# A change to a kernel

A Trainium2 kernel in raw Bass. Each change is traced through the code before it is run; then its result is given, and at the end why.

## The inputs

From the reference program:

~~~python
D_MODEL = 1024
BATCH = 1
SEQ = 1024
DEPTH = 1
GRID_W = 64
D_CONV = 512
CONV_WIDTH = 31
N_HEADS = 8
HEAD_DIM = 64
D_ATTN = N_HEADS * HEAD_DIM
WIN_H_MAX = 8
WIN_W = 16
N_EXPERTS = 64
TOP_K = 8
N_GROUPS = 8
TOPK_GROUPS = 4
D_EXPERT = 256
D_SHARED = 256
ROUTE_SCALE = 2.5
DISPATCH_BLOCK = 128
EPS = 1e-6
SPLITS = (D_CONV, 2 * D_CONV, 2 * D_CONV + D_ATTN, 2 * D_CONV + 2 * D_ATTN,
          2 * D_CONV + 3 * D_ATTN, 2 * D_CONV + 3 * D_ATTN + D_MODEL)
D_IN = 2 * D_CONV + 3 * D_ATTN + 2 * D_MODEL
kernel_name = 'hybrid_conformer_natten_moe_block'
_drawn_inputs = setup_inputs
def setup_inputs(seed: int = 0) -> dict:
    key = jax.random.key(seed)
    ks = jax.random.split(key, 24)
    L = DEPTH
    f32 = jnp.float32
    def nrm(k, shape, scale):
        return jax.random.normal(k, shape, f32) * scale
    return {
        'x': nrm(ks[0], (BATCH, SEQ, D_MODEL), 1.0),
        'norm_mix_g': 1.0 + nrm(ks[1], (L, D_MODEL), 0.02),
        'w_in': nrm(ks[2], (L, D_MODEL, D_IN), D_MODEL ** -0.5),
        'q_norm_g': 1.0 + nrm(ks[3], (L, HEAD_DIM), 0.02),
        'k_norm_g': 1.0 + nrm(ks[4], (L, HEAD_DIM), 0.02),
        'rpb': nrm(ks[5], (L, N_HEADS, 2 * WIN_H_MAX - 1, 2 * WIN_W - 1), 0.5),
        'conv_dw_w': nrm(ks[6], (L, CONV_WIDTH, 1, D_CONV), CONV_WIDTH ** -0.5),
        'conv_dw_b': nrm(ks[7], (L, D_CONV), 0.02),
        'conv_ln_g': 1.0 + nrm(ks[8], (L, D_CONV), 0.02),
        'conv_ln_b': nrm(ks[9], (L, D_CONV), 0.02),
        'w_conv_out': nrm(ks[10], (L, D_CONV, D_MODEL), D_CONV ** -0.5),
        'w_attn_out': nrm(ks[11], (L, D_ATTN, D_MODEL), D_ATTN ** -0.5),
        'w_o': nrm(ks[12], (L, D_MODEL, D_MODEL), D_MODEL ** -0.5),
        'norm_ffn_g': 1.0 + nrm(ks[13], (L, D_MODEL), 0.02),
        'w_router': nrm(ks[14], (L, D_MODEL, N_EXPERTS), D_MODEL ** -0.5),
        'router_bias': nrm(ks[15], (L, N_EXPERTS), 0.01),
        'w_exp_gate': nrm(ks[16], (L, N_EXPERTS, D_MODEL, D_EXPERT), D_MODEL ** -0.5),
        'w_exp_up': nrm(ks[17], (L, N_EXPERTS, D_MODEL, D_EXPERT), D_MODEL ** -0.5),
        'w_exp_down': nrm(ks[18], (L, N_EXPERTS, D_EXPERT, D_MODEL), D_EXPERT ** -0.5),
        'w_sh_gate': nrm(ks[19], (L, D_MODEL, D_SHARED), D_MODEL ** -0.5),
        'w_sh_up': nrm(ks[20], (L, D_MODEL, D_SHARED), D_MODEL ** -0.5),
        'w_sh_down': nrm(ks[21], (L, D_SHARED, D_MODEL), D_SHARED ** -0.5),
    }
def setup_inputs(seed=0):
    import zlib
    import numpy as np
    out = dict(_drawn_inputs(seed))
    spreads = {}
    factors = {'q_norm_g': 2.783, 'k_norm_g': 2.877}
    for name, (base, spread) in spreads.items():
        noise = np.random.default_rng([zlib.crc32(name.encode()), seed]).standard_normal(out[name].shape)
        drawn = base * np.exp(spread * noise) if base else spread * noise
        out[name] = __import__('jax').numpy.asarray(drawn.astype(out[name].dtype))
    for name, factor in factors.items():
        out[name] = (out[name] * factor).astype(out[name].dtype)
    return out
~~~

## The kernel

This version passes the check below. Parts that the changes do not touch are left out, as marked.

~~~python
from contextlib import ExitStack, nullcontext
import numpy as np
import concourse.bass as bass
from concourse import mybir
P = 128
T = 1024
D = 1024
NT = T // P
KD = D // P
D_CONV = 512
NC = D_CONV // P
TAPS = 31
PAD = TAPS // 2
CPAD = T + 2 * PAD
HEADS = 8
HD = 64
D_ATTN = HEADS * HD
PAIRS = HEADS // 2
GRID_W = 64
ROWS = T // GRID_W
WIN_H = 8
WIN_W = 16
WKEYS = WIN_H * GRID_W
RELH = 2 * WIN_H - 1
RELW = 2 * WIN_W - 1
RPB_PAD = 64
EXP = 64
GROUPS = 8
PER_GROUP = EXP // GROUPS
TOP_K = 8
F = 256
KF = F // P
WEXP = (2 * KD * F) + KF * D
MAXBLK = T * TOP_K // P + EXP
NBUF = 4
ROUTE_SCALE = 2.5
EPS = 1e-6
BIG = 65536.0
NEG = -1e30
ALU = mybir.AluOpType
ACT = mybir.ActivationFunctionType
F32 = mybir.dt.float32
I32 = mybir.dt.int32
BF16 = mybir.dt.bfloat16
SLOTC = 6
AX = mybir.AxisListType.X
C_ID, C_TRI, C_ONE, C_IOTA, C_MASK, C_ROW, C_EPS, C_PID, C_EMPTY, C_BASE = 0, 128, 256, 384, 512, 576, 584, 585, 586, 587
C_END = C_BASE + MAXBLK + 4
S_DW, S_DB, S_LG, S_LB, S_QG, S_KG, S_END = 0, NC * TAPS, NC * TAPS + 4, NC * TAPS + 8, NC * TAPS + 12, NC * TAPS + 13, NC * TAPS + 14
def build(nc, x, w_in, w_conv_out, w_attn_out, w_o, w_router, w_gate, w_up, w_down,
          w_sh_gate, w_sh_up, w_sh_down, mix_g, ffn_g, router_bias, rpb_rev, small, consts, out):
    with ExitStack() as ctx:
        def sb(name, cols, dt=F32):
            return ctx.enter_context(nc.sbuf_tensor(name, [P, cols], dt))
        def sem(name):
            return ctx.enter_context(nc.semaphore(name))
        h2_rows = nc.dram_tensor("h2_rows", [T, D], F32).ap()
        arena = sb("arena", 24704)
        qT = arena[:, 0:4096].rearrange("p (a t) -> p a t", a=PAIRS)
        kT = arena[:, 4096:8192].rearrange("p (a t) -> p a t", a=PAIRS)
        x_first = arena[:, 0:8192].rearrange("p (t d) -> p t d", t=NT)
# ... lines 62 to 66 left out
        conv_u = arena[:, 20608:24704].rearrange("p (c t) -> p c t", c=NC)
        rpb_raw = arena[:, 20608:20608 + PAIRS * RELH * GRID_W]
        h2T = arena[:, 16384:24576].rearrange("p (k t) -> p k t", k=KD)
        hx = sb("hx", 8192)
        hT = hx[:, :].rearrange("p (k t) -> p k t", k=KD)
        x2 = hx[:, :].rearrange("p (t d) -> p t d", t=NT)
        bias_t = sb("bias_t", PAIRS * RELH * GRID_W)
        biasT = bias_t[:, :].rearrange("p (a r c) -> p a r c", a=PAIRS, r=RELH)
        slot_key = bias_t[:, 0:512]
# ... lines 76 to 78 left out
        end_i = bias_t[:, 1352:1416].bitcast(I32)
# ... lines 80 to 84 left out
        hsT2 = [bias_t[:, 2048 + F * i:2048 + F * (i + 1)] for i in range(2)]
        silu2 = [bias_t[:, 2560 + F * i:2560 + F * (i + 1)] for i in range(2)]
        rt = bias_t[:, 3072:3328]
        wring = sb("wring", 8192)
        wchunk = [wring[:, 4096 * i:4096 * (i + 1)] for i in range(2)]
        onehot = [bias_t[:, o:o + NT * P // 2].bitcast(BF16).rearrange("p (t j) -> p t j", t=NT) for o in (512, 3328)]
        y_sb = [wring[:, 2048 + 1024 * i:2048 + 1024 * (i + 1)] for i in range(2)]
        wr_sb = wring[:, 4096 + 2048:4096 + 2048 + 512].rearrange("p (k e) -> p k e", k=KD)
        wshd_sb = wring[:, 4096:4096 + 2048].rearrange("p (k n) -> p k n", k=KF)
        wshgu_sb = wring[:, 0:4096].rearrange("p (g k f) -> p g k f", g=2, k=KD)
        xr_t = sb("xr_t", 2048)
        hr_t = sb("hr_t", 2048)
        xr = [xr_t[:, D * i:D * (i + 1)] for i in range(2)]
        hr = [hr_t[:, D * i:D * (i + 1)] for i in range(2)]
# ... lines 99 to 113 left out
        ps = [ctx.enter_context(nc.psum_tensor(f"ps{i}", [P, 512], F32)) for i in range(8)]
        s = {n: sem(n) for n in """const_in small_in row_in rpb_in x_in0 x_in1 x0_in x1_in x2_in x3_in x4_in x5_in x6_in x7_in w_in0 w_in1 wo_in vo_in misc_in
# ... lines 116 to 121 left out
            xo_done x2_ready h2_out h2_T h2T_evA h2T_evD r_done scores_ready
            sh_done shs_ready shh_ready shT_done shT_ev shd_done acc_ready
            rt_step sel_ready sum_ready cum_done blk_done tab_ready
            oh_step oh_ready idx_done idx_step xg_in0 xg_in1 xT_done xT_evA xT_evD gu_done silu_ready hs_ready
            hsT_done hsT_ev y_done y_evA y_evD y_out to_ready wl0 wl1 w_ready acc_out row_parts weight_ready weight_parts""".split()}
        def gchunk(slot, part, m):
            c = wchunk[slot]
            c = c[:, 0:2 * KD * P].rearrange("p (k n) -> p k n", k=KD) if part == "gate" else c[:, 2 * KD * P:2 * (KD + NC) * P].rearrange("p (k n) -> p k n", k=NC)
            return c[:, :, P * (m % 2):P * (m % 2) + P]
# ... lines 131 to 138 left out
        NPLAIN = len(plain)
        wload = [0, 0]
        chunk_at = []
        for i in range(NPLAIN + KD):
# ... lines 143 to 145 left out
            chunk_at.append((slot, wload[slot]))
        def chunk_used(eng, i):
            if i < NPLAIN:
                name, n = (("ag_done", NC), ("ag_done", 2 * NC), ("qk_done", NT), ("qk_done", 2 * NT), ("v_done", NT))[i]
            else:
                name, n = "m_done", 4 * (i - NPLAIN + 1)
            eng.wait_ge(s[name], n)
        def chunk_here(eng, i):
            eng.wait_ge(s[f"w_in{chunk_at[i][0]}"], chunk_at[i][1])
        def arena_w(e4, part):
            base = e4 * WEXP
            if part == "gu":
                return arena[:, bass.ds(base, 2 * KD * F)].rearrange("p (g k f) -> p g k f", g=2, k=KD)
            return arena[:, bass.ds(base + 2 * KD * F, KF * D)].rearrange("p (k n) -> p k n", k=KF)
        AG_STEPS = [(0, 0), (1, 0), (0, 1), (1, 1), (2, 0), (2, 1), (3, 0), (3, 1)]
        LN_STEP = 10
        scores = [rt[:, EXP * i:EXP * (i + 1)] for i in range(2)]
# ... lines 163 to 184 left out
        def load_plain(sp, i):
            slot = chunk_at[i][0]
            c = wchunk[slot].rearrange("p (k n) -> p k n", k=KD)
            at = 0
            for c0, n in plain[i]:
                sp.dma_start(c[:, :, at:at + n], w_in_k[:, :, c0:c0 + n]).then_inc(s[f"w_in{slot}"], 16)
                at += n
        def load_gates(sp, g):
            i = NPLAIN + g
            chunk_used(sp, i - 2)
            slot = chunk_at[i][0]
            c = wchunk[slot]
            c0 = 2 * P * (g % 4)
            gate0, w_k = ((GB0, ao_k), (GA0, co_k))[g // 4]
            sp.dma_start(c[:, 0:2 * KD * P].rearrange("p (k n) -> p k n", k=KD), w_in_k[:, :, gate0 + c0:gate0 + c0 + 2 * P]).then_inc(s[f"w_in{slot}"], 16)
            sp.dma_start(c[:, 2 * KD * P:2 * (KD + NC) * P].rearrange("p (k n) -> p k n", k=NC), w_k[:, :, c0:c0 + 2 * P]).then_inc(s[f"w_in{slot}"], 16)
        def load_expert(sp, e, buf, par):
            gu = arena_w(buf, "gu")
            for g, w in ((0, w_gate), (1, w_up)):
                sp.dma_start(gu[:, g].rearrange("p k f -> p (k f)"), w[bass.ds(e, 1)].rearrange("e (p k) f -> p (e k f)", k=KD)
                             ).then_inc(s[f"wl{par}"], 16)
            sp.dma_start(arena_w(buf, "dn").rearrange("p k n -> p (k n)"), w_down[bass.ds(e, 1)].rearrange("e (p k) n -> p (e k n)", k=KF)
                         ).then_inc(s[f"wl{par}"], 16)
        def expert_here(sp, e, par):
            if isinstance(e, int):
                v = 48 * (e // 2 + 1)
            else:
                v = 24 * e + (48 if par == 0 else 24)
            sp.wait_ge(s[f"wl{par}"], v)
            sp.sem_inc(s["w_ready"], 1)
        def query_block(pool, r, a):
            for hh in range(2):
                pr = slice(64 * hh, 64 * hh + 64)
                pool.tensor_copy(qblk[a % 2][pr, 64 * hh:64 * hh + 64], qT[pr, a, bass.ds(r * GRID_W, GRID_W)]
                                 ).then_inc(s["qblk_ready"], 1)
        def gather(pool, b, u, last_token):
            if isinstance(b, int):
                pool.wait_ge(s["idx_step"], 3 * b + 3)
                if b >= 2:
                    pool.wait_ge(s["xT_done"], b - 1)
            else:
                steps, turned = pool.to_reg(3 * b + 3), pool.to_reg(b - 1)
                pool.wait_ge(s["h2_out"], 16 * NT)
                pool.wait_ge(s["idx_step"], steps)
                pool.wait_ge(s["xT_done"], turned)
            pool.indirect_dma_start(hr[u % 2], None, h2_rows, bass.IndirectOffsetOnAxis(ap=idx_i[:, u:u + 1], axis=0),
                                    bounds_check=last_token, oob_is_err=False).then_inc(s[f"xg_in{u % 2}"], 16)
        def expert_of(eng, b):
            return eng.value_load(blk_i[0:1, bass.ds(b, 1)], min_val=0, max_val=EXP - 1)
        def window(r):
            if isinstance(r, int):
                return min(max(r - WIN_H // 2, 0), ROWS - WIN_H)
            first = (r > WIN_H // 2) * (r - WIN_H // 2) - (r > ROWS - WIN_H // 2) * (r - (ROWS - WIN_H // 2))
            return first.with_bounds(min_val=0, max_val=ROWS - WIN_H)
        def value_tile(r0):
            return (r0 % 2) * NT + r0 // 2
        def key_start(pe, r):
            return window(r) * GRID_W if isinstance(r, int) else pe.snap(window(r) * GRID_W)
        def value_start(pe, r):
            if isinstance(r, int):
                return value_tile(window(r)) * D_ATTN
            return pe.snap(value_tile(pe.snap(window(r))) * D_ATTN)
        def all_rows(eng, row):
            row(0, first=True)
            with eng.Fori(0, (ROWS - 2) // 2) as q:
                row(q * 2 + 1)
                row(q * 2 + 2)
            row(ROWS - 1, last=True)
        def score(pe, it, a, k0):
            pe.wait_ge(s["qblk_ready"], 2 * it + 2)
            mm = pe.matmul(ps[a][:, :], qblk[a % 2][:, :], kT[:, a, bass.ds(k0, WKEYS)], start=True, stop=True)
            mm.then_inc(s["s_done"], 1)
        def turn_p(pe, it, a):
            pe.wait_ge(s["p_ready"], it + 3)
            pe.wait_ge(s["pT_ev"], it + 1)
            for j in range(4):
                mm = pe.transpose(ps[4 + a % 2][:, P * j:P * j + P], half[4 + a % 2][:, P * j:P * j + P], ident)
            mm.then_inc(s["pT_done"], 1)
        def values(pe, it, a, v0):
            pe.wait_ge(s["pT_ev"], it + 3)
            pe.wait_ge(s["o_ev"], it + 4)
            for j in range(4):
                mm = pe.matmul(ps[6][:, 0:P], half[6 + a % 2][:, P * j:P * j + P],
                               arena[:, bass.ds(v0 + (8192 + j * D_ATTN + a * P), P)], start=(j == 0), stop=(j == 3))
            mm.then_inc(s["o_done"], 1)
        def turn_o(pe, it, a):
            pe.wait_ge(s["o_ev"], it + 5)
            pe.wait_ge(s["oT_ev"], 2 * it + 2)
            pe.transpose(ps[7][:, 0:P], osb[a % 2][:, :], ident).then_inc(s["oT_done"], 1)
        def slots(pe, b, par, e):
            pe.wait_ge(s["oh_ready"], b + 1)
            if not (isinstance(b, int) and b == 0):
                pe.wait_ge(s["idx_step"], 3 * b)
            for t in range(NT):
                mm = pe.matmul(ps[6][:, 256:256 + SLOTC], onehot[par][:, t, :], slot_tab[:, bass.ds(SLOTC * e + SLOTC * EXP * t, SLOTC)],
                               start=(t == 0), stop=(t == NT - 1))
            mm.then_inc(s["idx_done"], 1)
        def turn_x(pe, b, par):
            pe.wait_ge(s[f"xg_in{par}"], 8 * b + (16 if par == 0 else 8))
            if not (isinstance(b, int) and b == 0):
                pe.wait_ge(s["xT_evA"], b)
                pe.wait_ge(s["xT_evD"], b)
            for k in range(KD):
                mm = pe.transpose(ps[k // 4][:, P * (k % 4):P * (k % 4) + P], hr[par][:, k * P:(k + 1) * P], ident)
            mm.then_inc(s["xT_done"], 1)
        def gate_up(pe, b, par, e):
            pe.wait_ge(s["w_ready"], e + 1)
            pe.wait_ge(s["xT_evA"], b + 1)
            pe.wait_ge(s["xT_evD"], b + 1)
            if not (isinstance(b, int) and b == 0):
                pe.wait_ge(s["hs_ready"], b)
            for k in range(KD):
                mm = pe.matmul(ps[2 + par][:, :], xr[par][:, k * P:(k + 1) * P], gu_cols(e, k), start=(k == 0), stop=(k == KD - 1))
            mm.then_inc(s["gu_done"], 1)
        def turn_h(pe, b, par):
            pe.wait_ge(s["hs_ready"], b + 2)
            pe.wait_ge(s["hsT_ev"], b + 1)
            for k in range(KF):
                mm = pe.transpose(ps[7][:, P * k:P * k + P], hs2[par][:, P * k:P * k + P], ident)
            mm.then_inc(s["hsT_done"], 1)
        def down(pe, b, par, e):
            pe.wait_ge(s["hsT_ev"], b + 2)
            pe.wait_ge(s["y_evA"], b + 1)
            pe.wait_ge(s["y_evD"], b + 1)
            for n in range(2):
                for k in range(KF):
                    mm = pe.matmul(ps[4 + n][:, :], hsT2[par][:, P * k:P * k + P], dn_cols(e, k, n), start=(k == 0), stop=(k == KF - 1))
            mm.then_inc(s["y_done"], 1)
        def gu_cols(e, k):
            buf = (e % NBUF) * WEXP
            return arena[:, bass.ds(buf + k * F, KD * F + F)].rearrange("p (a f) -> p a f", f=F)[:, ::KD, :]
        def dn_cols(e, k, n):
            return arena[:, bass.ds((e % NBUF) * WEXP + (2 * KD * F + k * D + 512 * n), 512)]
        def rms_act(act, count, t, src):
            act.activation(hr[t % 2], src, ACT.Square, accum_out=st[:, t:t + 1]).then_inc(s["ssq_ready"], 1)
            act.wait_ge(s["ssq_ready"], count + 1)
            act.activation(st[:, 8 + t:9 + t], st[:, t:t + 1], ACT.Sqrt, bias=eps, scale=1.0 / D).then_inc(s["rms_ready"], 1)
        def hT_act(act, t):
            act.wait_ge(s["h_T"], t + 1)
            act.activation(hT[:, 0:4, P * t:P * t + P], ps[2 * (t % 2)][:, :].rearrange("p (k t) -> p k t", k=4), ACT.Copy).then_inc(s["hT_evA"], 1)
        def copy_pT(act, it, a):
            act.wait_ge(s["pT_done"], it + 3)
            act.wait_ge(s["o_done"], it + 1)
            act.activation(half[6 + a % 2], ps[4 + a % 2][:, :], ACT.Copy).then_inc(s["pT_ev"], 1)
        def copy_xT_act(act, b, par):
            act.wait_ge(s["xT_done"], b + 1)
            if not (isinstance(b, int) and b == 0):
                act.wait_ge(s["gu_done"], b)
            act.activation(xr[par][:, 0:512], ps[0][:, :], ACT.Copy).then_inc(s["xT_evA"], 1)
        def copy_hT(act, b, par):
            act.wait_ge(s["hsT_done"], b + 2)
            act.activation(hsT2[par], ps[7][:, 0:F], ACT.Copy).then_inc(s["hsT_ev"], 1)
        def store_acc(act, j):
            act.wait_ge(s["acc_ready"], 2 * (j + 1))
            act.dma_start(out_t[j], x2[:, j, :]).then_inc(s["acc_out"], 16)
        def all_blocks(eng, nblk, body):
            for u in range(4):
                body(u, u)
            with eng.Fori(1, MAXBLK // 4) as q:
                with eng.If(nblk > q * 4):
                    for u in range(4):
                        body(q * 4 + u, u)
        def silu_act(act, b, par):
            act.wait_ge(s["gu_done"], b + 2)
            if not (isinstance(b, int) and b == 0):
                act.wait_ge(s["hs_ready"], b)
            act.activation(silu2[par], ps[2 + par][:, 0:F], ACT.Silu).then_inc(s["silu_ready"], 1)
# ... lines 352 to 369 left out
        def tap_start(i):
            return min(3 * min(i, 2 * NT) + 5 * min(max(i - 2 * NT, 0), NT) + 4 * max(i - 3 * NT, 0), NC * TAPS)
        def bias_max(dve, it, a, d0):
            dve.wait_ge(s["s_done"], it + 1)
            dve.tensor_tensor(half[a].rearrange("p (r c) -> p r c", r=WIN_H), ps[a][:, :].rearrange("p (r c) -> p r c", r=WIN_H),
                              biasT[:, a, bass.ds(d0, WIN_H), :], ALU.add).then_inc(s["s_biased"], 1)
            dve.wait_ge(s["s_biased"], it + 1)
            dve.tensor_reduce(st[:, 80 + a:81 + a], half[a], AX, ALU.max, negate=True).then_inc(s["negmax_ready"], 1)
        def out_rows(dve, it, a):
            dve.wait_ge(s["p_ready"], it + 3)
            dve.reciprocal(st[:, 96 + a:97 + a], st[:, 88 + a:89 + a]).then_inc(s["rowinv_ready"], 1)
            dve.wait_ge(s["rowinv_ready"], it + 1)
            dve.wait_ge(s["o_done"], it + 3)
            dve.wait_ge(s["oT_done"], it + 1)
            dve.tensor_scalar(osb[a % 2][:, :], ps[6][:, 0:P], st[:, 96 + a:97 + a], None, ALU.mult).then_inc(s["o_ev"], 1)
        def out_cols(dve, it, a, r):
            dve.wait_ge(s["oT_done"], it + 3)
            for hh in range(2):
                pr = slice(64 * hh, 64 * hh + 64)
                dve.tensor_copy(attnT[pr, a, bass.ds(r * GRID_W, GRID_W)], ps[7][pr, 64 * hh:64 * hh + 64]
                                ).then_inc(s["oT_ev"], 1)
# ... lines 391 to 421 left out
            dve.tensor_scalar(weight[t % 2], r_mo, r_inv, ROUTE_SCALE, ALU.mult, ALU.mult).then_inc(s["weight_ready"], 1)
        def one_hot(dve, b, par):
            e = 0 if isinstance(b, int) and b == 0 else expert_of(dve, b)
            keys = slot_key.rearrange("p (t e) -> p e t", t=NT)[:, bass.ds(e, 1), :].rearrange("p e t -> p (e t)")
            dve.tensor_scalar(gcol[par], keys, cst[:, bass.ds(C_BASE + b, 1)], None, ALU.subtract).then_inc(s["oh_step"], 1)
            dve.wait_ge(s["oh_step"], b + 1)
            if not (isinstance(b, int) and b < 2):
                dve.wait_ge(s["idx_done"], b - 1)
            dve.tensor_tensor(onehot[par], gcol[par].unsqueeze(2).to_broadcast([P, NT, P]), iota.unsqueeze(1).to_broadcast([P, NT, P]), ALU.is_equal
                              ).then_inc(s["oh_ready"], 1)
        def slot_rows(dve, b, u):
            dve.wait_ge(s["idx_done"], b + 1)
            if not (isinstance(b, int) and b < 4):
                dve.wait_ge(s["to_ready"], b - 3)
            dve.tensor_reduce(slot_w2[:, :, u], ps[6][:, 256:256 + SLOTC].rearrange("p (a c) -> p a c", a=2), AX, ALU.add).then_inc(s["idx_step"], 1)
            dve.wait_ge(s["idx_step"], 3 * b + 1)
            dve.tensor_scalar(idx_i[:, u:u + 1], slot_w2[:, 0, u:u + 1], BIG, None, ALU.add).then_inc(s["idx_step"], 1)
            dve.tensor_scalar(idx_i[:, 8 + u:9 + u], slot_w2[:, 0, u:u + 1], BIG, cst[:, C_EMPTY:C_EMPTY + 1], ALU.add, ALU.min
                              ).then_inc(s["idx_step"], 1)
        def copy_xT_dve(dve, b, par):
            dve.wait_ge(s["xT_done"], b + 1)
            if not (isinstance(b, int) and b == 0):
                dve.wait_ge(s["gu_done"], b)
            dve.tensor_copy(xr[par][:, 512:1024], ps[1][:, :]).then_inc(s["xT_evD"], 1)
        def weigh(dve, b, u):
            par = u % 2
            dve.wait_ge(s["silu_ready"], b + 1)
            dve.wait_ge(s["idx_step"], 3 * b + 3)
            if not (isinstance(b, int) and b == 0):
                dve.wait_ge(s["hsT_done"], b)
            dve.scalar_tensor_tensor(out=hs2[par].rearrange("p (k q) -> p q k", k=KF), in0=silu2[par].rearrange("p (q k) -> p q k", k=KF),
                                     scalar=slot_w2[:, 1, u:u + 1], in1=ps[2 + par][:, F:2 * F].rearrange("p (q k) -> p q k", k=KF),
                                     op0=ALU.mult, op1=ALU.mult).then_inc(s["hs_ready"], 1)
        block = ctx.enter_context(nc.Block())
        @block.sync
        def _(sp):
            sp.dma_start(x_first[:, 0, :], x_t[0]).then_inc(s["x0_in"], 16)
            sp.dma_start(cst[:, :], consts).then_inc(s["const_in"], 16)
            sp.dma_start(gate_row[:, :], mix_g.partition_broadcast(P)).then_inc(s["row_in"], 16)
            for t in range(1, NT):
                sp.dma_start(x_first[:, t, :], x_t[t]).then_inc(s[f"x{t}_in"], 16)
                if t == 3:
                    load_plain(sp, 0)
            sp.dma_start(sml[:, :], small).then_inc(s["small_in"], 16)
            load_plain(sp, 1)
            for i in range(2, NPLAIN):
                chunk_used(sp, i - 2)
                load_plain(sp, i)
            load_gates(sp, 0)
            sp.wait_ge(s["v_ev"], NT)
            sp.dma_start(v_rows[0:64, NT:2 * NT - 1, :], v_rows[64:128, 0:NT - 1, :]).then_inc(s["vo_in"], 16)
            sp.dma_start(v_rows[64:128, NT:2 * NT - 1, :], v_rows[0:64, 1:NT, :]).then_inc(s["vo_in"], 16)
            load_gates(sp, 1)
            for g in range(2, 6):
                load_gates(sp, g)
            sp.wait_ge(s["m_done"], 2 * KD)
            sp.dma_start(wo_sb, w_o.rearrange("(k p) n -> p k n", p=P)).then_inc(s["wo_in"], 16)
            sp.dma_start(gate_row[:, :], ffn_g.partition_broadcast(P)).then_inc(s["row_in"], 16)
            for g in range(6, 8):
                load_gates(sp, g)
            sp.wait_ge(s["merged_ready"], 2 * KD)
            for t in range(NT):
                if t >= 2:
                    sp.wait_ge(s["x2_ready"], 2 * (t - 1))
                sp.dma_start(xr[t % 2], x_t[t]).then_inc(s[f"x_in{t % 2}"], 16)
                if t == 0:
                    chunk_used(sp, NPLAIN + 7)
                    sp.dma_start(rb_row, router_bias.partition_broadcast(P)).then_inc(s["misc_in"], 16)
                    sp.dma_start(wr_sb, w_router.rearrange("(p k) e -> p k e", k=KD)).then_inc(s["misc_in"], 16)
                    sp.dma_start(wshgu_sb[:, 0], w_sh_gate.rearrange("(p k) f -> p k f", k=KD)).then_inc(s["misc_in"], 16)
                    sp.dma_start(wshgu_sb[:, 1], w_sh_up.rearrange("(p k) f -> p k f", k=KD)).then_inc(s["misc_in"], 16)
                    sp.dma_start(wshd_sb, w_sh_down.rearrange("(p k) n -> p k n", k=KF)).then_inc(s["misc_in"], 16)
            sp.wait_ge(s["xo_done"], 2 * NT)
            for e in range(NBUF):
                if e == 2:
                    sp.wait_ge(s["sh_done"], NT)
                load_expert(sp, e, e, e % 2)
                if e:
                    expert_here(sp, e - 1, (e - 1) % 2)
            sp.wait_ge(s["tab_ready"], 3)
            with sp.Fori(0, EXP // NBUF - 1) as q:
                for j in range(NBUF):
                    last = sp.value_load(end_i[0:1, bass.ds(q * NBUF + j, 1)], min_val=0, max_val=MAXBLK)
                    sp.wait_ge(s["y_done"], last)
                    load_expert(sp, q * NBUF + (NBUF + j), j, j % 2)
                    expert_here(sp, q * NBUF + (NBUF + j - 1), (j - 1) % 2)
            expert_here(sp, EXP - 1, 1)
        @block.gpsimd
        def _(pool):
            for c in range(NC):
# ... lines 512 to 548 left out
                pool.tensor_copy(tab[:, :, :, i], row_less_big.unsqueeze(2).to_broadcast([P, NT, EXP])).then_inc(s["row_parts"], 1)
# ... lines 550 to 552 left out
                    pool.tensor_tensor(row_less_big, row_less_big, tab[:, :, 0, i], ALU.subtract).then_inc(s["row_parts"], 1)
# ... lines 554 to 561 left out
                    pool.tensor_copy(tab[:, t, :, 3 + i], w).then_inc(s["weight_parts"], 1)
# ... lines 563 to 565 left out
                        pool.tensor_tensor(w, w, tab[:, t, :, 3 + i], ALU.subtract).then_inc(s["weight_parts"], 1)
# ... lines 567 to 575 left out
            def body(b, u):
                gather(pool, b + 3, (u + 3) % 4, last_token)
                copied, before, named = pool.to_reg(b + 2), pool.to_reg(16 * b), pool.to_reg(b + 1)
                pool.wait_ge(s["acc_out"], 16 * (NT + 1))
                if not (isinstance(b, int) and b == 0):
                    pool.wait_ge(s["y_out"], before)
                pool.tensor_copy(to_i[:, 0:1], idx_i[:, 8 + u:9 + u]).then_inc(s["to_ready"], 1)
                pool.wait_ge(s["acc_out"], 16 * (NT + 1))
                pool.wait_ge(s["to_ready"], named)
                pool.wait_ge(s["y_evA"], copied)
                pool.wait_ge(s["y_evD"], copied)
                pool.indirect_dma_start(out, bass.IndirectOffsetOnAxis(ap=to_i[:, 0:1], axis=0),
                                        y_sb[u % 2], None, bounds_check=last_row, oob_is_err=True, compute_op=ALU.add
                                        ).then_inc(s["y_out"], 16)
# ... lines 590 to 592 left out
        def _(pe):
# ... lines 594 to 621 left out
            def value_rows(t):
                if t >= 2:
                    pe.wait_ge(s["v_ev"], t - 1)
                for k in range(KD):
                    mm = pe.matmul(ps[4 + t % 2][:, :], hT[:, k, P * t:P * t + P], wchunk[0][:, 512 * k:512 * k + 512],
                                   start=(k == 0), stop=(k == KD - 1))
                mm.then_inc(s["v_done"], 1)
# ... lines 629 to 791 left out
            pe.sem_inc(s["gu_done"], 1)
            pe.sem_inc(s["hsT_done"], 1)
            nblk = pe.value_load(end_i[0:1, EXP - 1:EXP], min_val=0, max_val=MAXBLK)
            turn_x(pe, 0, 0)
            pe.wait_ge(s["acc_ready"], 2 * NT)
            gate_up(pe, 0, 0, 0)
            turn_x(pe, 1, 1)
            turn_h(pe, 0, 0)
            gate_up(pe, 1, 1, expert_of(pe, 1))
            def body(b, u):
                slots(pe, b + 3, (u + 1) % 2, expert_of(pe, b + 3))
                turn_x(pe, b + 2, u % 2)
                down(pe, b, u % 2, expert_of(pe, b))
                turn_h(pe, b + 1, (u + 1) % 2)
                gate_up(pe, b + 2, u % 2, expert_of(pe, b + 2))
            all_blocks(pe, nblk, body)
        @block.scalar
        def _(act):
            act.wait_ge(s["const_in"], 16)
            def rms(t):
                act.wait_ge(s[f"x{t}_in"], 16)
                if t >= 2:
                    act.wait_ge(s["h_T"], t - 1)
                rms_act(act, t, t, x_first[:, t, :])
            def sigmoid(it):
                act.wait_ge(s["ag_done"], it + 1)
                if it >= 2:
                    act.wait_ge(s["u_ready"], it - 1)
                act.activation(half[it % 2], ps[5 + 2 * (it % 2)][:, :], ACT.Sigmoid).then_inc(s["sig_ready"], 1)
# ... lines 821 to 871 left out
            def squares(n):
                if n:
                    act.wait_ge(s["var_done"], 1)
                for c in range(NC):
                    act.wait_ge(s["cen_ready"], n * NC + c + 1)
                    act.activation(half[2 + c], conv_u[:, c, 512 * n:512 * n + 512], ACT.Square).then_inc(s["csq_ready"], 1)
            def deviation(n):
                act.wait_ge(s["var_done"], n + 1)
                if n:
                    act.wait_ge(s["lrstd_ready"], 1)
                act.activation(half[6], ps[6 + n][:, :], ACT.Sqrt, bias=eps, scale=1.0 / D_CONV).then_inc(s["sd_ready"], 1)
            def conv_silu(n):
                for c in range(NC):
                    act.wait_ge(s["un_ready"], n * NC + c + 1)
                    act.activation(conv_u[:, c, 512 * n:512 * n + 512], conv_u[:, c, 512 * n:512 * n + 512], ACT.Silu,
                                   scale=sml[:, S_LG + c:S_LG + c + 1], bias=sml[:, S_LB + c:S_LB + c + 1]).then_inc(s["uT_ready"], 1)
# ... lines 888 to 921 left out
            for i in range(NT + 1):
# ... lines 923 to 927 left out
                if i >= 1:
                    j = i - 1
                    act.wait_ge(s["shT_done"], j + 1)
                    if j >= 2:
                        act.wait_ge(s["shd_done"], 2 * (j - 1))
                    act.activation(hsT2[j % 2], ps[7][:, 0:F], ACT.Copy).then_inc(s["shT_ev"], 1)
                if i >= 2:
                    store_acc(act, i - 2)
            store_acc(act, NT - 1)
            act.dma_start(out_t[NT], x2[:, 0, :]).then_inc(s["acc_out"], 16)
            act.wait_ge(s["tab_ready"], 3)
            nblk = act.value_load(end_i[0:1, EXP - 1:EXP], min_val=0, max_val=MAXBLK)
            act.sem_inc(s["hsT_ev"], 1)
            act.sem_inc(s["y_evA"], 1)
            copy_xT_act(act, 0, 0)
            silu_act(act, 0, 0)
            copy_xT_act(act, 1, 1)
            copy_hT(act, 0, 0)
            def body(b, u):
                silu_act(act, b + 1, (u + 1) % 2)
                copy_xT_act(act, b + 2, u % 2)
                act.wait_ge(s["y_done"], b + 1)
                if not (isinstance(b, int) and b < 2):
                    act.wait_ge(s["y_out"], 16 * b - 16)
                act.activation(y_sb[u % 2][:, 0:512], ps[4][:, :], ACT.Copy).then_inc(s["y_evA"], 1)
                copy_hT(act, b + 1, (u + 1) % 2)
            all_blocks(act, nblk, body)
        @block.vector
        def _(dve):
            def norm(t):
                norm_rows(dve, t, t, x_first[:, t, :], t >= 2 and ("h_T", t - 1), hr[t % 2])
            def copy_hT_dve(j):
                dve.wait_ge(s["h_T"], j + 1)
                dve.tensor_copy(hT[:, 4:8, P * j:P * j + P], ps[2 * (j % 2) + 1][:, :].rearrange("p (k t) -> p k t", k=4)).then_inc(s["hT_evD"], 1)
            def glu(it):
                c, n = AG_STEPS[it]
                dve.wait_ge(s["sig_ready"], it + 1)
                dve.tensor_tensor(conv_in[:, c, PAD + 512 * n:PAD + 512 * n + 512], ps[4 + 2 * (it % 2)][:, :],
                                  half[it % 2], ALU.mult).then_inc(s["u_ready"], 1)
# ... lines 967 to 1020 left out
            def center(n):
                dve.wait_ge(s["mu_done"], n + 1)
                for c in range(NC):
                    u = conv_u[:, c, 512 * n:512 * n + 512]
                    dve.scalar_tensor_tensor(out=u, in0=ps[4 + n][:, :], scalar=-1.0 / D_CONV, in1=u, op0=ALU.mult, op1=ALU.add).then_inc(s["cen_ready"], 1)
# ... lines 1026 to 1056 left out
            def step(ins):
                count[0] += 1
                ins.then_inc(s["rt_step"], 1)
                dve.wait_ge(s["rt_step"], count[0])
# ... lines 1061 to 1097 left out
            def block_table():
                dve.wait_ge(s["blk_done"], 1)
                dve.tensor_copy(blk_i[0:1, 0:MAXBLK], ps[5][0:1, P:P + MAXBLK]).then_inc(s["tab_ready"], 1)
                dve.wait_ge(s["tab_ready"], 3)
# ... lines 1102 to 1127 left out
            nblk = dve.value_load(end_i[0:1, EXP - 1:EXP], min_val=0, max_val=MAXBLK)
            dve.sem_inc(s["hs_ready"], 1)
            dve.sem_inc(s["y_evD"], 1)
            copy_xT_dve(dve, 0, 0)
            weigh(dve, 0, 0)
            copy_xT_dve(dve, 1, 1)
            def body(b, u):
                weigh(dve, b + 1, (u + 1) % 4)
                slot_rows(dve, b + 3, (u + 3) % 4)
                copy_xT_dve(dve, b + 2, u % 2)
                one_hot(dve, b + 4, u % 2)
                dve.wait_ge(s["y_done"], b + 1)
                if not (isinstance(b, int) and b < 2):
                    dve.wait_ge(s["y_out"], 16 * b - 16)
                dve.tensor_copy(y_sb[u % 2][:, 512:1024], ps[5][:, :]).then_inc(s["y_evD"], 1)
            all_blocks(dve, nblk, body)
def _constants():
    p = np.arange(P)
    c = np.zeros((P, C_END), np.float32)
    c[:, C_ID:C_ID + P] = np.eye(P)
    c[:, C_TRI:C_TRI + P] = p[:, None] < p[None, :]
    c[:, C_ONE:C_ONE + P] = 1.0
    c[:, C_IOTA:C_IOTA + P] = p[None, :]
    q = p % GRID_W
    start = np.clip(q - WIN_W // 2, 0, GRID_W - WIN_W)
    col = np.arange(GRID_W)[None, :]
    c[:, C_MASK:C_MASK + GRID_W] = (col >= start[:, None]) & (col < start[:, None] + WIN_W)
    t = np.arange(NT)[None, :]
    c[:, C_ROW:C_ROW + NT] = P * t + p[:, None] - BIG
    c[:, C_EMPTY] = T + p
    c[:, C_EPS] = EPS
    c[:, C_PID] = p
    c[:, C_BASE:C_BASE + MAXBLK + 4] = P * np.arange(MAXBLK + 4)[None, :]
    return c
def kernel(x, norm_mix_g, w_in, q_norm_g, k_norm_g, rpb, conv_dw_w, conv_dw_b, conv_ln_g, conv_ln_b, w_conv_out,
# ... lines 1163 to 1165 left out
    def chan(v):
        return np.asarray(v).reshape(NC, P, -1).transpose(1, 0, 2).reshape(P, -1)
    small = np.concatenate([chan(np.asarray(conv_dw_w)[0, :, 0, :].T), chan(conv_dw_b[0]), chan(conv_ln_g[0]), chan(conv_ln_b[0]),
                            np.tile(np.asarray(q_norm_g)[0], 2)[:, None], np.tile(np.asarray(k_norm_g)[0], 2)[:, None]], axis=1)
# ... lines 1170 to 1180 left out
    args = [nc.dram_tensor(k, v.shape, mybir.dt.from_np(v.dtype), kind="ExternalInput").ap() for k, v in arrays.items()]
    out = nc.dram_tensor("out", (T + P, D), F32, kind="ExternalOutput").ap()
# ... lines 1183 to 1186 left out
~~~

## The check

Each version is built for the chip and then run in the instruction-level simulator with its race detector on. The run must end, and the outputs must be finite and agree with the reference within bounds. A version can fail by a data race, a semaphore race, a deadlock, NaN or inf, wrong values, a read of memory that it has not written, or a refusal by the build. The simulator fills memory that was never written with NaN and refuses most reads of bytes that still belong to an earlier tile.

## Change 1, to the kernel above

~~~diff
--- before.py
+++ after.py
@@ -25,14 +25,18 @@
 RELW = 2 * WIN_W - 1
 RPB_PAD = 64
 EXP = 64
+ARENA = 24704
 GROUPS = 8
 PER_GROUP = EXP // GROUPS
 TOP_K = 8
 F = 256
 KF = F // P
-WEXP = (2 * KD * F) + KF * D
+GU = 2 * KD * F
+DN = KF * D
+HALF_GU = GU // 2
 MAXBLK = T * TOP_K // P + EXP
-NBUF = 4
+NGU = 2
+NDN = 4
 ROUTE_SCALE = 2.5
 EPS = 1e-6
 BIG = 65536.0
@@ -42,6 +46,7 @@
 F32 = mybir.dt.float32
 I32 = mybir.dt.int32
 BF16 = mybir.dt.bfloat16
+F32R = mybir.dt.float32r
 SLOTC = 6
 AX = mybir.AxisListType.X
 C_ID, C_TRI, C_ONE, C_IOTA, C_MASK, C_ROW, C_EPS, C_PID, C_EMPTY, C_BASE = 0, 128, 256, 384, 512, 576, 584, 585, 586, 587
@@ -55,7 +60,9 @@
         def sem(name):
             return ctx.enter_context(nc.semaphore(name))
         h2_rows = nc.dram_tensor("h2_rows", [T, D], F32).ap()
-        arena = sb("arena", 24704)
+        main_at = nc.sbuf_base
+        main = sb("main", ARENA + 8192 + 2048)
+        arena = main[:, 0:ARENA]
         qT = arena[:, 0:4096].rearrange("p (a t) -> p a t", a=PAIRS)
         kT = arena[:, 4096:8192].rearrange("p (a t) -> p a t", a=PAIRS)
         x_first = arena[:, 0:8192].rearrange("p (t d) -> p t d", t=NT)
@@ -67,9 +74,15 @@
         conv_u = arena[:, 20608:24704].rearrange("p (c t) -> p c t", c=NC)
         rpb_raw = arena[:, 20608:20608 + PAIRS * RELH * GRID_W]
         h2T = arena[:, 16384:24576].rearrange("p (k t) -> p k t", k=KD)
-        hx = sb("hx", 8192)
-        hT = hx[:, :].rearrange("p (k t) -> p k t", k=KD)
-        x2 = hx[:, :].rearrange("p (t d) -> p t d", t=NT)
+        hx = main[:, ARENA:ARENA + 8192]
+        hT = hx.rearrange("p (k t) -> p k t", k=KD)
+        x2 = hx.rearrange("p (t d) -> p t d", t=NT)
+        xr_t = main[:, ARENA + 8192:ARENA + 8192 + 2048]
+        raw_gu = main[:, 0:NGU * GU]
+        raw_dn = main[:, NGU * GU:NGU * GU + NDN * DN]
+        PARTS = NGU * GU + NDN * DN
+        w_lo = nc.alloc_sbuf_tensor_at("w_lo", [P, 2 * GU], F32R, offset=main_at + 4 * PARTS)
+        w_hi = nc.alloc_sbuf_tensor_at("w_hi", [P, 2 * GU], F32R, offset=main_at + 4 * (PARTS + 2 * GU))
         bias_t = sb("bias_t", PAIRS * RELH * GRID_W)
         biasT = bias_t[:, :].rearrange("p (a r c) -> p a r c", a=PAIRS, r=RELH)
         slot_key = bias_t[:, 0:512]
@@ -85,14 +98,16 @@
         hsT2 = [bias_t[:, 2048 + F * i:2048 + F * (i + 1)] for i in range(2)]
         silu2 = [bias_t[:, 2560 + F * i:2560 + F * (i + 1)] for i in range(2)]
         rt = bias_t[:, 3072:3328]
+        wring_at = nc.sbuf_base
         wring = sb("wring", 8192)
+        x_hi = nc.alloc_sbuf_tensor_at("x_hi", [P, 2 * D], F32R, offset=wring_at + 4 * 4096)
+        x_lo = nc.alloc_sbuf_tensor_at("x_lo", [P, 2 * D], F32R, offset=wring_at + 4 * 6144)
         wchunk = [wring[:, 4096 * i:4096 * (i + 1)] for i in range(2)]
         onehot = [bias_t[:, o:o + NT * P // 2].bitcast(BF16).rearrange("p (t j) -> p t j", t=NT) for o in (512, 3328)]
         y_sb = [wring[:, 2048 + 1024 * i:2048 + 1024 * (i + 1)] for i in range(2)]
         wr_sb = wring[:, 4096 + 2048:4096 + 2048 + 512].rearrange("p (k e) -> p k e", k=KD)
         wshd_sb = wring[:, 4096:4096 + 2048].rearrange("p (k n) -> p k n", k=KF)
         wshgu_sb = wring[:, 0:4096].rearrange("p (g k f) -> p g k f", g=2, k=KD)
-        xr_t = sb("xr_t", 2048)
         hr_t = sb("hr_t", 2048)
         xr = [xr_t[:, D * i:D * (i + 1)] for i in range(2)]
         hr = [hr_t[:, D * i:D * (i + 1)] for i in range(2)]
@@ -122,8 +137,8 @@
             xo_done x2_ready h2_out h2_T h2T_evA h2T_evD r_done scores_ready
             sh_done shs_ready shh_ready shT_done shT_ev shd_done acc_ready
             rt_step sel_ready sum_ready cum_done blk_done tab_ready
-            oh_step oh_ready idx_done idx_step xg_in0 xg_in1 xT_done xT_evA xT_evD gu_done silu_ready hs_ready
-            hsT_done hsT_ev y_done y_evA y_evD y_out to_ready wl0 wl1 w_ready acc_out row_parts weight_ready weight_parts""".split()}
+            oh_step oh_ready idx_done idx_step xg_in0 xg_in1 xT_done xT_hi xT_lo gu_done silu_ready hs_ready
+            hsT_done hsT_ev y_done y_evA y_evD y_out to_ready gl0 gl1 dl0 dl1 gu_here dn_here w_hi_ready w_lo_ready acc_out row_parts weight_ready weight_parts""".split()}
         def gchunk(slot, part, m):
             c = wchunk[slot]
             c = c[:, 0:2 * KD * P].rearrange("p (k n) -> p k n", k=KD) if part == "gate" else c[:, 2 * KD * P:2 * (KD + NC) * P].rearrange("p (k n) -> p k n", k=NC)
@@ -152,11 +167,6 @@
             eng.wait_ge(s[name], n)
         def chunk_here(eng, i):
             eng.wait_ge(s[f"w_in{chunk_at[i][0]}"], chunk_at[i][1])
-        def arena_w(e4, part):
-            base = e4 * WEXP
-            if part == "gu":
-                return arena[:, bass.ds(base, 2 * KD * F)].rearrange("p (g k f) -> p g k f", g=2, k=KD)
-            return arena[:, bass.ds(base + 2 * KD * F, KF * D)].rearrange("p (k n) -> p k n", k=KF)
         AG_STEPS = [(0, 0), (1, 0), (0, 1), (1, 1), (2, 0), (2, 1), (3, 0), (3, 1)]
         LN_STEP = 10
         scores = [rt[:, EXP * i:EXP * (i + 1)] for i in range(2)]
@@ -198,20 +208,21 @@
             gate0, w_k = ((GB0, ao_k), (GA0, co_k))[g // 4]
             sp.dma_start(c[:, 0:2 * KD * P].rearrange("p (k n) -> p k n", k=KD), w_in_k[:, :, gate0 + c0:gate0 + c0 + 2 * P]).then_inc(s[f"w_in{slot}"], 16)
             sp.dma_start(c[:, 2 * KD * P:2 * (KD + NC) * P].rearrange("p (k n) -> p k n", k=NC), w_k[:, :, c0:c0 + 2 * P]).then_inc(s[f"w_in{slot}"], 16)
-        def load_expert(sp, e, buf, par):
-            gu = arena_w(buf, "gu")
+        def load_gu(sp, e, par):
+            gu = raw_gu[:, GU * par:GU * (par + 1)].rearrange("p (g k f) -> p g k f", g=2, k=KD)
             for g, w in ((0, w_gate), (1, w_up)):
                 sp.dma_start(gu[:, g].rearrange("p k f -> p (k f)"), w[bass.ds(e, 1)].rearrange("e (p k) f -> p (e k f)", k=KD)
-                             ).then_inc(s[f"wl{par}"], 16)
-            sp.dma_start(arena_w(buf, "dn").rearrange("p k n -> p (k n)"), w_down[bass.ds(e, 1)].rearrange("e (p k) n -> p (e k n)", k=KF)
-                         ).then_inc(s[f"wl{par}"], 16)
-        def expert_here(sp, e, par):
+                             ).then_inc(s[f"gl{par}"], 16)
+        def load_dn(sp, e, j):
+            sp.dma_start(raw_dn[:, DN * j:DN * (j + 1)], w_down[bass.ds(e, 1)].rearrange("e (p k) n -> p (e k n)", k=KF)
+                         ).then_inc(s[f"dl{j % 2}"], 16)
+        def here(sp, name, per, e, par):
             if isinstance(e, int):
-                v = 48 * (e // 2 + 1)
+                v = 16 * per * (e // 2 + 1)
             else:
-                v = 24 * e + (48 if par == 0 else 24)
-            sp.wait_ge(s[f"wl{par}"], v)
-            sp.sem_inc(s["w_ready"], 1)
+                v = 8 * per * e + (16 * per if par == 0 else 8 * per)
+            sp.wait_ge(s[("gl" if name == "gu_here" else "dl") + str(par)], v)
+            sp.sem_inc(s[name], 1)
         def query_block(pool, r, a):
             for hh in range(2):
                 pr = slice(64 * hh, 64 * hh + 64)
@@ -282,19 +293,21 @@
         def turn_x(pe, b, par):
             pe.wait_ge(s[f"xg_in{par}"], 8 * b + (16 if par == 0 else 8))
             if not (isinstance(b, int) and b == 0):
-                pe.wait_ge(s["xT_evA"], b)
-                pe.wait_ge(s["xT_evD"], b)
+                pe.wait_ge(s["xT_lo"], 2 * b)
             for k in range(KD):
                 mm = pe.transpose(ps[k // 4][:, P * (k % 4):P * (k % 4) + P], hr[par][:, k * P:(k + 1) * P], ident)
             mm.then_inc(s["xT_done"], 1)
         def gate_up(pe, b, par, e):
-            pe.wait_ge(s["w_ready"], e + 1)
-            pe.wait_ge(s["xT_evA"], b + 1)
-            pe.wait_ge(s["xT_evD"], b + 1)
+            pe.wait_ge(s["w_hi_ready"], 2 * e + 2)
+            pe.wait_ge(s["w_lo_ready"], 2 * e + 2)
+            pe.wait_ge(s["xT_hi"], 2 * b + 2)
+            pe.wait_ge(s["xT_lo"], 2 * b + 2)
             if not (isinstance(b, int) and b == 0):
                 pe.wait_ge(s["hs_ready"], b)
             for k in range(KD):
-                mm = pe.matmul(ps[2 + par][:, :], xr[par][:, k * P:(k + 1) * P], gu_cols(e, k), start=(k == 0), stop=(k == KD - 1))
+                cols = slice(D * par + P * k, D * par + P * k + P)
+                for i, (xp, wp) in enumerate(((x_hi, w_hi), (x_hi, w_lo), (x_lo, w_hi))):
+                    mm = pe.matmul(ps[2 + par][:, :], xp[:, cols], gu_cols(wp, e, k), start=(k == 0 and i == 0), stop=(k == KD - 1 and i == 2))
             mm.then_inc(s["gu_done"], 1)
         def turn_h(pe, b, par):
             pe.wait_ge(s["hs_ready"], b + 2)
@@ -303,6 +316,7 @@
                 mm = pe.transpose(ps[7][:, P * k:P * k + P], hs2[par][:, P * k:P * k + P], ident)
             mm.then_inc(s["hsT_done"], 1)
         def down(pe, b, par, e):
+            pe.wait_ge(s["dn_here"], e + 1)
             pe.wait_ge(s["hsT_ev"], b + 2)
             pe.wait_ge(s["y_evA"], b + 1)
             pe.wait_ge(s["y_evD"], b + 1)
@@ -310,11 +324,28 @@
                 for k in range(KF):
                     mm = pe.matmul(ps[4 + n][:, :], hsT2[par][:, P * k:P * k + P], dn_cols(e, k, n), start=(k == 0), stop=(k == KF - 1))
             mm.then_inc(s["y_done"], 1)
-        def gu_cols(e, k):
-            buf = (e % NBUF) * WEXP
-            return arena[:, bass.ds(buf + k * F, KD * F + F)].rearrange("p (a f) -> p a f", f=F)[:, ::KD, :]
+        def gu_cols(w, e, k):
+            return w[:, bass.ds((e % 2) * GU + k * F, KD * F + F)].rearrange("p (a f) -> p a f", f=F)[:, ::KD, :]
         def dn_cols(e, k, n):
-            return arena[:, bass.ds((e % NBUF) * WEXP + (2 * KD * F + k * D + 512 * n), 512)]
+            return raw_dn[:, bass.ds((e % NDN) * DN + (k * D + 512 * n), 512)]
+        def first_block(eng, b, e, e_before, split):
+            if isinstance(b, int) and b == 0:
+                split(eng, b, e)
+            else:
+                with eng.If(e > e_before):
+                    split(eng, b, e)
+        def split_hi(act, b, e):
+            act.wait_ge(s["gu_here"], e + 1)
+            if not (isinstance(b, int) and b == 0):
+                act.wait_ge(s["gu_done"], b)
+            for j in range(2):
+                act.activation(w_hi[:, bass.ds((e % 2) * GU + j * HALF_GU, HALF_GU)], raw_gu[:, bass.ds((e % NGU) * GU + j * HALF_GU, HALF_GU)],
+                               ACT.Copy).then_inc(s["w_hi_ready"], 1)
+        def split_lo(dve, b, e):
+            for j in range(2):
+                dve.wait_ge(s["w_hi_ready"], 2 * e + (1 + j))
+                dve.tensor_tensor(w_lo[:, bass.ds((e % 2) * GU + j * HALF_GU, HALF_GU)], raw_gu[:, bass.ds((e % NGU) * GU + j * HALF_GU, HALF_GU)],
+                                  w_hi[:, bass.ds((e % 2) * GU + j * HALF_GU, HALF_GU)], ALU.subtract).then_inc(s["w_lo_ready"], 1)
         def rms_act(act, count, t, src):
             act.activation(hr[t % 2], src, ACT.Square, accum_out=st[:, t:t + 1]).then_inc(s["ssq_ready"], 1)
             act.wait_ge(s["ssq_ready"], count + 1)
@@ -330,7 +361,8 @@
             act.wait_ge(s["xT_done"], b + 1)
             if not (isinstance(b, int) and b == 0):
                 act.wait_ge(s["gu_done"], b)
-            act.activation(xr[par][:, 0:512], ps[0][:, :], ACT.Copy).then_inc(s["xT_evA"], 1)
+            for j in range(2):
+                act.activation(x_hi[:, D * par + 512 * j:D * par + 512 * j + 512], ps[j][:, :], ACT.Copy).then_inc(s["xT_hi"], 1)
         def copy_hT(act, b, par):
             act.wait_ge(s["hsT_done"], b + 2)
             act.activation(hsT2[par], ps[7][:, 0:F], ACT.Copy).then_inc(s["hsT_ev"], 1)
@@ -439,10 +471,10 @@
             dve.tensor_scalar(idx_i[:, 8 + u:9 + u], slot_w2[:, 0, u:u + 1], BIG, cst[:, C_EMPTY:C_EMPTY + 1], ALU.add, ALU.min
                               ).then_inc(s["idx_step"], 1)
         def copy_xT_dve(dve, b, par):
-            dve.wait_ge(s["xT_done"], b + 1)
-            if not (isinstance(b, int) and b == 0):
-                dve.wait_ge(s["gu_done"], b)
-            dve.tensor_copy(xr[par][:, 512:1024], ps[1][:, :]).then_inc(s["xT_evD"], 1)
+            for j in range(2):
+                dve.wait_ge(s["xT_hi"], 2 * b + (1 + j))
+                dve.tensor_tensor(x_lo[:, D * par + 512 * j:D * par + 512 * j + 512], ps[j][:, :],
+                                  x_hi[:, D * par + 512 * j:D * par + 512 * j + 512], ALU.subtract).then_inc(s["xT_lo"], 1)
         def weigh(dve, b, u):
             par = u % 2
             dve.wait_ge(s["silu_ready"], b + 1)
@@ -492,20 +524,30 @@
                     sp.dma_start(wshgu_sb[:, 1], w_sh_up.rearrange("(p k) f -> p k f", k=KD)).then_inc(s["misc_in"], 16)
                     sp.dma_start(wshd_sb, w_sh_down.rearrange("(p k) n -> p k n", k=KF)).then_inc(s["misc_in"], 16)
             sp.wait_ge(s["xo_done"], 2 * NT)
-            for e in range(NBUF):
-                if e == 2:
-                    sp.wait_ge(s["sh_done"], NT)
-                load_expert(sp, e, e, e % 2)
-                if e:
-                    expert_here(sp, e - 1, (e - 1) % 2)
+            for e in range(NGU):
+                load_gu(sp, e, e)
+            for e in range(NDN):
+                load_dn(sp, e, e)
+            for e in range(NGU):
+                here(sp, "gu_here", 2, e, e)
+            for e in range(NDN - 1):
+                here(sp, "dn_here", 1, e, e % 2)
             sp.wait_ge(s["tab_ready"], 3)
-            with sp.Fori(0, EXP // NBUF - 1) as q:
-                for j in range(NBUF):
-                    last = sp.value_load(end_i[0:1, bass.ds(q * NBUF + j, 1)], min_val=0, max_val=MAXBLK)
+            for e in range(2, 4):
+                sp.wait_ge(s["w_lo_ready"], 2 * e - 2)
+                load_gu(sp, e, e % 2)
+                here(sp, "gu_here", 2, e, e % 2)
+            with sp.Fori(0, EXP // NDN - 1) as q:
+                for j in range(NDN):
+                    e = q * NDN + (NDN + j)
+                    sp.wait_ge(s["w_lo_ready"], 2 * e - 2)
+                    load_gu(sp, e, j % 2)
+                    last = sp.value_load(end_i[0:1, bass.ds(q * NDN + j, 1)], min_val=0, max_val=MAXBLK)
                     sp.wait_ge(s["y_done"], last)
-                    load_expert(sp, q * NBUF + (NBUF + j), j, j % 2)
-                    expert_here(sp, q * NBUF + (NBUF + j - 1), (j - 1) % 2)
-            expert_here(sp, EXP - 1, 1)
+                    load_dn(sp, e, j)
+                    here(sp, "gu_here", 2, e, j % 2)
+                    here(sp, "dn_here", 1, q * NDN + (NDN + j - 1), (j - 1) % 2)
+            here(sp, "dn_here", 1, EXP - 1, 1)
         @block.gpsimd
         def _(pool):
             for c in range(NC):
@@ -794,8 +836,8 @@
             nblk = pe.value_load(end_i[0:1, EXP - 1:EXP], min_val=0, max_val=MAXBLK)
             turn_x(pe, 0, 0)
             pe.wait_ge(s["acc_ready"], 2 * NT)
+            turn_x(pe, 1, 1)
             gate_up(pe, 0, 0, 0)
-            turn_x(pe, 1, 1)
             turn_h(pe, 0, 0)
             gate_up(pe, 1, 1, expert_of(pe, 1))
             def body(b, u):
@@ -939,13 +981,19 @@
             nblk = act.value_load(end_i[0:1, EXP - 1:EXP], min_val=0, max_val=MAXBLK)
             act.sem_inc(s["hsT_ev"], 1)
             act.sem_inc(s["y_evA"], 1)
+            act.wait_ge(s["acc_out"], 16 * (NT + 1))
+            first_block(act, 0, 0, None, split_hi)
             copy_xT_act(act, 0, 0)
+            e1 = expert_of(act, 1)
+            first_block(act, 1, e1, 0, split_hi)
+            copy_xT_act(act, 1, 1)
             silu_act(act, 0, 0)
-            copy_xT_act(act, 1, 1)
             copy_hT(act, 0, 0)
+            first_block(act, 2, expert_of(act, 2), e1, split_hi)
             def body(b, u):
                 silu_act(act, b + 1, (u + 1) % 2)
                 copy_xT_act(act, b + 2, u % 2)
+                first_block(act, b + 3, expert_of(act, b + 3), expert_of(act, b + 2), split_hi)
                 act.wait_ge(s["y_done"], b + 1)
                 if not (isinstance(b, int) and b < 2):
                     act.wait_ge(s["y_out"], 16 * b - 16)
@@ -1128,9 +1176,13 @@
             nblk = dve.value_load(end_i[0:1, EXP - 1:EXP], min_val=0, max_val=MAXBLK)
             dve.sem_inc(s["hs_ready"], 1)
             dve.sem_inc(s["y_evD"], 1)
+            first_block(dve, 0, 0, None, split_lo)
             copy_xT_dve(dve, 0, 0)
+            e1 = expert_of(dve, 1)
+            first_block(dve, 1, e1, 0, split_lo)
+            copy_xT_dve(dve, 1, 1)
             weigh(dve, 0, 0)
-            copy_xT_dve(dve, 1, 1)
+            first_block(dve, 2, expert_of(dve, 2), e1, split_lo)
             def body(b, u):
                 weigh(dve, b + 1, (u + 1) % 4)
                 slot_rows(dve, b + 3, (u + 3) % 4)
@@ -1140,6 +1192,7 @@
                 if not (isinstance(b, int) and b < 2):
                     dve.wait_ge(s["y_out"], 16 * b - 16)
                 dve.tensor_copy(y_sb[u % 2][:, 512:1024], ps[5][:, :]).then_inc(s["y_evD"], 1)
+                first_block(dve, b + 3, expert_of(dve, b + 3), expert_of(dve, b + 2), split_lo)
             all_blocks(dve, nblk, body)
 def _constants():
     p = np.arange(P)
~~~

### Trace

1. The hunks, in order.
- Constants: GU = 2·8·256 = 4096, DN = 2·1024 = 2048, HALF_GU = 2048, NGU = 2, NDN = 4, plus F32R.
- `main` has 24704+8192+2048 = 34944 columns and holds arena, hx and xr_t. `raw_gu`, `raw_dn`, `w_lo` and `w_hi` lie over it.
- `x_hi` and `x_lo` lie over wring 4096..8192.
- Semaphores: xT_evA/xT_evD become xT_hi/xT_lo. wl0/wl1/w_ready become gl0/gl1, dl0/dl1, gu_here, dn_here, w_hi_ready and w_lo_ready.
- `arena_w` goes. `load_expert` splits into `load_gu` and `load_dn`, and `expert_here` becomes `here`.
- `turn_x`, `gate_up`, `down`, `gu_cols` and `dn_cols` change; gate/up becomes three F32R products. `first_block`, `split_hi` and `split_lo` are new.
- `copy_xT_act` and `copy_xT_dve` write high and low parts.
- The sync stream is reordered, the PE, ACT and DVE prologues change, and so do the ACT and DVE bodies.

2. Layout. raw_gu is 0..8192 and raw_dn is 8192..16384. w_lo is 16384..24576 and w_hi is 24576..32768. hx is 24704..32896, so w_hi lies on x2, and w_lo lies exactly on h2T. xr_t starts at 32896, beyond both. No column total grows, since xr_t and hx only moved.

3. Does `split_hi` overwrite x2 before it is stored? ACT first executes `act.wait_ge(s["acc_out"], 16 * (NT + 1))`. That is 144, all nine stores, so the full count is required. The stores also follow `acc_ready`, hence the shared matmuls that used h2T. `split_lo` waits for w_hi_ready, so w_lo is behind the same wait. wshd_sb and wr_sb, under x_hi and x_lo, had their uses before it too. That wait closes these overlays for the printed readers.

4. Down weights 2 and 3 occupy 12288..16384 and now load without `sh_done`. h2T begins at 16384, so `sp.wait_ge(s["xo_done"], 2 * NT)` covers the earlier printed contents. Other aliases in left-out lines cannot be settled here.

5. Operands. ACT writes w_hi and x_hi as F32R. DVE writes the F32R residuals. In `copy_xT_dve` only one tensor input is PSUM, within the Trainium skill's PSUM rule for VectorE. Each output is 512 columns, one bank. `gu_cols` at k = 7 spans 1792..4096 inside its slot, and `::KD` picks rows 0 and 8, gate and up. The 24 products run from `start=(k == 0 and i == 0)` to the last i == 2, one accumulation group.

6. PSUM sharing in the x copy. DVE reads ps[0] after xT_hi reaches 2b+1, while ACT may read ps[1], a different bank. DVE reads ps[1] after 2b+2. `turn_x(b)` waits for xT_lo ≥ 2b, so both banks have been read. Block 1 waits for 2, given by block 0. x_hi's reuse waits for gu_done ≥ b; with the initial increment that means gate_up(b−2) finished, the prior user of that parity.

7. Weight split reuse. At the first block b of expert e, `act.wait_ge(s["gu_done"], b)` covers gate_up through b−2. With one or more blocks for expert e−1, the last block of e−2 is at most b−2. Expert 2 reuses slot 0 only then. For raw_gu, sync waits for w_lo_ready ≥ 2e−2: 2 for expert 2, 4 for expert 3, 6 for expert 4. Expert e−2 contributes exactly through that value, and its low split follows its high split. If an expert had no block the counts would fall short; the table code is partly left out, so no such fault is claimed.

8. Is there a cycle between splitting and down? For e = 4, sync needs expert 2 split. dn_here already covers 0..2, and DVE's split in body b2−3 needs only down(b2−3), expert 1 or lower. For e = 5, dn_here covers 0..3. In general w_lo_ready for e−2 needs down weights of e−3 at most, with e−2 announced. `load_dn` then waits for end[e−4]. ACT's split ahead of that down needs at most expert e−2, and gu_here already covers e−1. The last trip, e = 63, has the same offsets, and the trailing `here` announces down 63. No cycle appears.

9. Prologue: PE does turn_x(0), turn_x(1), gate_up(0). ACT does split 0, copy 0, optional split 1, copy 1, silu 0. DVE mirrors it. Block 1's split needs gu_done ≥ 1, the initial increment. Block 2's split needs 2, after gate_up(0). These waits are satisfiable.

10. Gate/up arrival counts. gl0 receives two DMAs for expert 0, total 32, and `here` waits for 32. Expert 2 issues only after that wait, then 64. In the loop e = 4 gives 16·4+32 = 96, and e = 5 gives 16·5+16 = 96. One expert at a time is outstanding per gl semaphore, and the target is its entire total. This counting is sound.

11. Down arrival counts. `for e in range(NDN): load_dn(sp, e, e)` issues all four, with `.then_inc(s[f"dl{j % 2}"], 16)`. dl0 serves experts 0 and 2; dl1 serves 1 and 3. No wait lies between these issues. Afterwards `here(sp, "dn_here", 1, 0, 0)` computes v = 16·1·(0+1) = 16 and waits for dl0 ≥ 16, while up to 32 increments are due from two transfers. Expert 1 similarly waits for dl1 ≥ 16 with expert 3 in flight.

12. Can queue order protect that threshold? The Trainium skill's DMA page says completion is not FIFO per issuing engine, and that two in-flight DMAs sharing a semaphore can meet an earlier threshold through the later one's increments. Eight engines of load 0 and eight of load 2 can make 16 while expert 0 is incomplete. The gu waits between do not observe dl0 or dl1, and the loads they count were issued before the down loads, so they close nothing.

13. What did the removed code have? It loaded 0, loaded 1, waited for 0 at wl0 = 48, loaded 2, waited for 1 at wl1 = 48, then loaded 3. Expert 2 was issued before the wait for 1, but on the other parity; expert 3 followed that wait. Each parity had one expert outstanding. The new batch loses exactly that separation.

14. Does the race continue in the loop? `here` for down 2 waits for dl0 ≥ 32, all of loads 0 and 2. Load 4 follows it. The wait for down 3 is dl1 ≥ 32, all of 1 and 3, while load 4 uses dl0. Later trips are separated; only the waits for experts 0 and 1 are ambiguous.

15. Ranking. The ambiguous dl0 wait exists on every run, whichever increments arrive first. Its consequence, `down` reading a partly landed raw_dn, depends on arrival order and comes after the wait. The forecast is a semaphore race at the first down-weight announcement. The remaining uncertainty is whether the detector treats transfers issued from one queue as ordered.

Verdict before the run: it fails with a semaphore race (chance of passing: 12 in 100).

### Result

The version was refused by the build.

~~~text
AssertionError: SBUF tensor w_lo_49 offset=82017 not aligned to 32
  line 1236, in kernel: build(nc, *args, out)
  line 84, in build: w_lo = nc.alloc_sbuf_tensor_at("w_lo", [P, 2 * GU], F32R, offset=main_at + 4 * PARTS)
~~~

## Trying a fix

The message refuses w_lo at offset 82017, which is no multiple of 32. PARTS is 2·4096 + 4·2048 = 16384, so 4 * PARTS is 65536 and main_at was 16481. The line `main_at = nc.sbuf_base` records the odd allocation mark before `sb("main", ...)`; main itself presumably starts at the next multiple of 32, 16512. A repair must supply that start, so that w_lo and w_hi are aligned and also match main's columns. Rounding the base cures all offsets built on it; rounding one offset would not. The same unrounded reading stands at `wring_at`, under x_hi and x_lo, and is rounded too. Step 11 already found the fault that the build error hides: loads 2 and 3 must follow the waits for loads 0 and 1.

~~~diff
--- before.py
+++ after.py
@@ -61,5 +61,5 @@
             return ctx.enter_context(nc.semaphore(name))
         h2_rows = nc.dram_tensor("h2_rows", [T, D], F32).ap()
-        main_at = nc.sbuf_base
+        main_at = (nc.sbuf_base + 31) // 32 * 32
         main = sb("main", ARENA + 8192 + 2048)
         arena = main[:, 0:ARENA]
@@ -99,5 +99,5 @@
         silu2 = [bias_t[:, 2560 + F * i:2560 + F * (i + 1)] for i in range(2)]
         rt = bias_t[:, 3072:3328]
-        wring_at = nc.sbuf_base
+        wring_at = (nc.sbuf_base + 31) // 32 * 32
         wring = sb("wring", 8192)
         x_hi = nc.alloc_sbuf_tensor_at("x_hi", [P, 2 * D], F32R, offset=wring_at + 4 * 4096)
@@ -528,8 +528,10 @@
                 load_gu(sp, e, e)
             for e in range(NDN):
+                if e >= 2:
+                    here(sp, "dn_here", 1, e - 2, e % 2)
                 load_dn(sp, e, e)
             for e in range(NGU):
                 here(sp, "gu_here", 2, e, e)
-            for e in range(NDN - 1):
+            for e in range(2, NDN - 1):
                 here(sp, "dn_here", 1, e, e % 2)
             sp.wait_ge(s["tab_ready"], 3)
~~~

With 16512 the offsets become 82048 and 114816, both multiples of 32. The down waits become 16 on dl0 and dl1 before loads 2 and 3 are issued, then 32; dn_here still counts 0, 1, 2 before the loop, so no total changes. The risks are an allocator that aligns main more coarsely than 32, F32R operand rules not yet reached by the build, and overlays that rest on left-out lines. Chance of passing: 66 in 100.

The patched version passed the check.

The run confirms the patched version as a whole: it builds and passes; it was not run on a chip. The patch cures the fault for the check. No run tested the `wring_at` or the `load_dn` hunk alone. The latter gives up overlap: loads 2 and 3 wait for loads 0 and 1. "must follow the waits" is too strong: one semaphore per slot would also do. The start of `main` was guessed.

## Why change 1 failed

The rule comes from the message: as it is called here, `alloc_sbuf_tensor_at` takes only offsets that are multiples of 32. For the trace's column ranges to hold, the base must also be the address where `main` begins, which a base read before that allocation need not give. Before the change no printed line placed a tensor by offset: expert weights were slices of `arena`, and `hx` and `xr_t` came from `sb`.

On a chip. The build refuses this version, so no program exists and nothing reaches a chip.

The trace in hindsight. Step 2 went wrong. It worked only in columns ("raw_gu is 0..8192") and took column 0 of `main` to be the byte in `main_at`. Step 5 checked dtypes and banks, but no start address. The printed pair `main_at = nc.sbuf_base` and `main = sb("main", ...)` shows a base that is read before the allocation and never rounded; its exact value is not in the printed code.

An omission in step 2: `w_hi` begins at 24576, so it also covers the last 128 columns of `arena`, the tail of `conv_u`, and not only `hx`.

The verdict foresaw a failure but named another fault. That one, in steps 11 to 13, was never run, because the build stopped first. It stands on the code: the increments of load 2 on `dl0` are ordered neither after the wait for 16 nor after the increments of load 0, and `dl1` has the same with loads 1 and 3. The patched version removes it, so its pass does not show whether the check would have reported it.

To carry over. When a change places tensors by byte offset over an existing allocation, check the resulting offsets in bytes: that each meets the alignment the builder requires, and, where the layout is counted in columns of that allocation, that the base is the address where the allocation really starts.
